# A change to a kernel

A Trainium2 kernel in raw Bass. Each change is traced through the code before it is run; then its result is given, and at the end why.

## The inputs

From the reference program:

~~~python
D_MODEL = 1024
BATCH = 1
SEQ = 512
DEPTH = 1
N_META = 16
D_MIX = 2 * D_MODEL
D_SSD = D_MIX // 2
SSD_HEAD_DIM = 64
SSD_HEADS = D_SSD // SSD_HEAD_DIM
SSD_GROUPS = 2
SSD_HEADS_PER_GROUP = SSD_HEADS // SSD_GROUPS
SSD_STATE = 128
SSD_CONV = 4
SSD_CHUNK = 256
D_XBC = D_SSD + 2 * SSD_GROUPS * SSD_STATE
D_S5 = D_MIX - D_SSD
S5_GROUP_WIDTH = 16
S5_GROUPS = D_S5 // S5_GROUP_WIDTH
S5_STATE = 64
D_FF = 4 * D_MODEL
D_IN_PROJ = D_SSD + D_XBC + SSD_HEADS + D_S5
NORM_EPS = 1e-5
DT_MIN = 0.001
DT_MAX = 0.1
_first_inputs = first_inputs
_narrow_inputs = first_inputs
DEPTH_2 = 2
CTX_LEN = 256
GRID_W = 64
CONV_DIM = 512
CONV_K = 31
NA_HEADS = 8
HEAD_DIM = 64
NA_DIM = NA_HEADS * HEAD_DIM
NA_KH_MAX = 8
NA_KW = 16
ROPE_THETA = 10000.0
FFN_DIM = 2816
FFN_CONV_K = 3
N_BRANCH = 2
EPS = 1e-6
GLU_END = 2 * CONV_DIM
QKV_END = GLU_END + 3 * NA_DIM
IN_DIM = QKV_END + N_BRANCH * D_MODEL
_drawn_inputs = setup_inputs
def setup_inputs(seed=0):
    out = dict(first_inputs(seed))
    for name, value in second_inputs(seed + 1).items():
        if name != "x":
            out[name + "_2"] = value
    return out
def setup_inputs(seed=0):
    import zlib
    import numpy as np
    out = dict(_drawn_inputs(seed))
    spreads = {}
    factors = {'lam_re': 6.675,
     'ctx_2': 2.748,
     'norm1_g_2': 8.0,
     'conv_dw_b_2': 8.0,
     'conv_ln_g_2': 8.0,
     'conv_ln_b_2': 8.0,
     'na_rpb_2': 8.0,
     'norm2_g_2': 6.392,
     'ffn_dw_b_2': 6.896,
     'final_norm_g_2': 2.837}
    for name, (base, spread) in spreads.items():
        noise = np.random.default_rng([zlib.crc32(name.encode()), seed]).standard_normal(out[name].shape)
        drawn = base * np.exp(spread * noise) if base else spread * noise
        out[name] = jnp.asarray(drawn.astype(out[name].dtype))
    for name, factor in factors.items():
        out[name] = (out[name] * factor).astype(out[name].dtype)
    return out
~~~

## The kernel

This version passes the check below. Parts that the changes do not touch are left out, as marked.

~~~python
import math
import numpy as np
import concourse.bass as bass
import concourse.mybir as mybir
from concourse.alu_op_type import AluOpType as ALU
F32 = mybir.dt.float32
F32R = mybir.dt.float32r
ACT = mybir.ActivationFunctionType
AX = mybir.AxisListType
P = 128
DM = 1024
NT = DM // P
SEQ, N_META = 512, 16
TM = SEQ + N_META
# ... lines 15 to 17 left out
CHUNK = 128
# ... lines 19 to 31 left out
FF2_TILES = 22
# ... lines 33 to 37 left out
R = 4
CREDIT = 4
U_U, U_DT, U_XBC, U_Z = 0, 8, 9, 21
U_OUT1, U_GLU, U_OUT2, U_FF = 29, 37, 53, 61
N_B1 = U_FF + 4 * 16
N_ADA = 2 * 48
U_ADA = U_GLU + R
N_LAYER = 20 + 24 + 8 + 16 + 8 + 16 + 8 + 12 + 8
N_UNITS = N_B1 + 3 * N_LAYER + 8
# ... lines 47 to 62 left out
NCONST = 1664 + NCH * CHUNK
class Steps:
    def __init__(self, sem, names, first=0):
        self.sem, self.names, self.n = sem, names, len(names)
# ... lines 67 to 71 left out
    def credit(self, eng):
        eng.nop().then_inc(self.sem, CREDIT * self.n)
    def past(self, step, i=0, back=0):
        return (i + (self.first + CREDIT - back)) * self.n + self.names.index(step) + 1
def build(nc, A, out):
# ... lines 77 to 80 left out
    def sem(name):
        return nc.alloc_semaphore(name)
# ... lines 83 to 90 left out
    O_H, O_HC, O_X = 48 * K, 64 * K, 72 * K
    res = at("res", [P, NT, SEQ], O_H)
# ... lines 93 to 96 left out
    O_HH = O_X + 2 * XB
    O_HL = O_HH + 16 * K
    hhi = at("hhi", [P, NT, SEQ], O_HH, F32R)
    hlo = at("hlo", [P, NT, SEQ], O_HL, F32R)
    O_C = O_HL + 16 * K
    cst = at("cst", [P, NCONST], O_C)
    O_V = O_C + NCONST * 4
    vec = at("vec", [P, NVEC], O_V)
    O_M = O_V + NVEC * 4
    mod = at("mod", [P, 2, 48, 2], O_M)
    cs = at("cs", [P, 8, 2], O_M + 768)
# ... lines 108 to 111 left out
    SC = O_KC + 8 * K
    ps = nc.alloc_psum_tensor("ps", [P, 8, 512], F32)
    ident = cst[:, CONST["ident"]:CONST["ident"] + P]
    ones = cst[:, CONST["ones"]:CONST["ones"] + P]
    ones512 = cst[:, CONST["ones512"]:CONST["ones512"] + P]
    tri = cst[:, CONST["tri"]:CONST["tri"] + P]
    rot = cst[:, CONST["rot"]:CONST["rot"] + P]
    cosT = cst[:, CONST["cos"]:CONST["cos"] + SEQ]
    sinT = cst[:, CONST["sin"]:CONST["sin"] + SEQ]
    keep = cst[0:16, CONST["keep"]:CONST["keep"] + NCH * CHUNK]
    def col(name, k=0):
        return vec[:, bass.ds(VEC[name][0] + k, 1)]
    def colr(name, n, k=0):
        return vec[:, VEC[name][0] + k:VEC[name][0] + k + n]
    landed = [sem(f"w_landed{s}") for s in range(R)]
    hi_done = [sem(f"w_hi{s}") for s in range(R)]
# ... lines 128 to 134 stand in the diff
        return g % R, g // R + i * rb
    def raw_round(g, i=0, rb=0):
        return slot(g, i, rb)[1] + (N_ADA // R if g >= U_ADA else 0)
    def loop(eng, n, body):
        if n == 1:
            body(0)
        else:
            with eng.Fori(0, n) as i:
                body(i)
    def acc(s, T):
# ... lines 145 to 147 left out
    def split_hi(act, g, i=0, rb=0):
        if g >= N_UNITS:
            return
        s, rnd = slot(g, i, rb)
        act.wait_ge(landed[s], (raw_round(g, i, rb) + 1) * 16)
        act.wait_ge(unit_done[s], rnd + 1)
        act.activation(whi[:, s], wraw[:, s], ACT.Copy).then_inc(hi_done[s], 1)
# ... lines 155 to 157 left out
        s, rnd = slot(g, i, rb)
        pool.wait_ge(hi_done[s], rnd + 1)
        pool.tensor_tensor(wlo[:, s], wraw[:, s], whi[:, s].bitcast(F32), ALU.subtract).then_inc(lo_done[s], 1)
    def pool_units(pool, U, n, per=4):
        def body(i):
            for j in range(per):
                split_lo(pool, U + j + R, i, per // R)
        loop(pool, n, body)
    def act_units(act, U, n, per=4):
        def body(i):
            for j in range(per):
                split_hi(act, U + j + R, i, per // R)
        loop(act, min(n, (N_UNITS - R - U) // per), body)
# ... lines 171 to 174 left out
    def hi_split(pe, g, i, rb):
        pe.wait_ge(hi_done[slot(g, i, rb)[0]], slot(g, i, rb)[1] + 1)
    def lo_split(pe, g, i, rb):
        pe.wait_ge(lo_done[slot(g, i, rb)[0]], raw_round(g if g < U_GLU else g + R, i, rb) + (1 if g < U_GLU else 0))
    def pe_unit(pe, g, i, rb, xh, xl, T, nk=8, dual=False, wide=False, c0=0):
        s, rnd = slot(g, i, rb)
        hi_split(pe, g, i, rb)
        pe.wait_ge(acc_free[s], rnd + 1)
# ... lines 183 to 187 left out
        for kt in range(nk):
# ... lines 189 to 191 left out
        for kt in range(nk):
            last = product(wlo, xh, kt, False, kt % 4 == 3 if dual else kt == nk - 1)
        last.then_inc(unit_done[s], 1)
    def pe_quad(pe, g, i, rb, xh, xl, T, nk=8, hi=None, lo=None, wide=False, c0=0):
        tail = nk - 2
        def product(j, w, x, kt, start=False, stop=False):
# ... lines 198 to 201 left out
        for kt in range(tail):
            if hi is not None:
                hi(pe, kt)
            for j in range(R):
                if kt == 0:
                    hi_split(pe, g + j, i, rb)
                    pe.wait_ge(acc_free[slot(g + j, i, rb)[0]], slot(g + j, i, rb)[1] + 1)
# ... lines 209 to 216 left out
        for j in range(R):
# ... lines 218 to 225 left out
            last.then_inc(unit_done[slot(g + j, i, rb)[0]], 1)
    def read_out(g, i=0, rb=0, back=0):
        return slot(g, i, rb)[1] + 2 - back
    def all_freed(eng, U):
        for s in range(R):
            eng.wait_ge(acc_free[s], (U - 1 - s) // R + 2 if U > s else 1)
    NS = SC + 32 * K
    nsq = at("nsq", [P, 2, TM], NS)
    nacc = at("nacc", [P, TM], NS + 8 * TM)
    nrs = at("nrs", [P, TM], NS + 12 * TM)
    ntt = at("ntt", [P, 2, TM], NS + 16 * TM)
    nst = at("nst", [P, 2, 5], NS + 24 * TM)
    n_sq, n_acc, n_sum, n_root, n_rec, n_row, n_t, n_hi, n_lo, n_fin = (
        steps("norm_square", "sq"), steps("norm_squares_added", "acc"), steps("norm_sum", "sum"),
        steps("norm_root", "root"), steps("norm_reciprocal", "rec"), steps("norm_row", "row"),
        steps("norm_scaled", "t"), steps("norm_hi", "hi"),
# ... lines 242 to 254 stand in the diff
            ins = act.activation(nst[:, 0, 0:T // P], ps[:, 6, 0:T // P], ACT.Sqrt, bias=col(eps))
        if tail:
            ins = act.activation(nst[0:tail, 0, T // P:T // P + 1], ps[0:tail, 6, T // P:T // P + 1], ACT.Sqrt, bias=col(eps)[0:tail])
# ... lines 258 to 261 left out
        if split:
            for kt in range(NT):
                act.wait_ge(n_t.sem, n_t.past("t", hi_before[n] + kt))
                b = shift(kt) if shift else 0.0
                act.activation((dst or (xhi, xlo))[0][:, kt, 0:T], ntt[:, kt % 2, 0:T], ACT.Identity, bias=b).then_inc(n_hi.sem, 1)
    def norm_pe(pe, n, T):
        pe.wait_ge(n_acc.sem, n_acc.past("acc", n * NT + NT - 1))
        for j, w in token_tiles(T):
            last = pe.matmul(ps[0:w, 6, j:j + 1], nacc[:, j * P:j * P + w], ones[:, 0:1], start=True, stop=True)
        last.then_inc(n_sum.sem, 1)
        pe.wait_ge(n_rec.sem, n_rec.past("rec", n))
        for j, w in token_tiles(T):
            for lo, hi in [(j * P, j * P + w)] if T <= 512 or j != 2 else [(256, 264), (264, 384)]:
                bank, at0 = (7, 0) if T <= 512 else (6, 0) if lo < HALF else (7, HALF)
                last = pe.matmul(ps[:, bank, lo - at0:hi - at0], nst[0:w, 1, j:j + 1].to_broadcast([w, P]),
# ... lines 277 to 290 stand in the diff
            ins = dve.reciprocal(nst[:, 1, 0:T // P], nst[:, 0, 0:T // P])
        if tail:
            ins = dve.reciprocal(nst[0:tail, 1, T // P:T // P + 1], nst[0:tail, 0, T // P:T // P + 1])
# ... lines 294 to 300 left out
        if not split:
            for kt in range(NT):
                dve.scalar_tensor_tensor(src(kt), src(kt), gain(kt), r, ALU.mult, ALU.mult).then_inc(n_fin.sem, 1)
            dve.drain()
            return
        yhi, ylo = dst or (xhi, xlo)
        h0 = hi_before[n]
        t = lambda kt: ntt[:, kt % 2, 0:T]
        def scaled(kt):
            dve.scalar_tensor_tensor(t(kt), src(kt), gain(kt), r, ALU.mult, ALU.mult).then_inc(n_t.sem, 1)
        scaled(0)
        for kt in range(NT):
# ... lines 313 to 320 left out
    NORM = {"mix": 0, "ssd": 1, "s5": 2, "mlp": 3, "final1": 4, "c0a": 5, "c0b": 6, "l0a": 7, "l0b": 8,
# ... lines 322 to 326 left out
    def normed(name):
        return dict(hi=lambda pe, kt: pe.wait_ge(n_hi.sem, n_hi.past("hi", hi_before[NORM[name]] + kt)),
                    lo=lambda pe, kt: pe.wait_ge(n_lo.sem, n_lo.past("lo", hi_before[NORM[name]] + kt)))
    TB = O_KC
    xin = at("xin", [P, NT, TM], O_HH)
# ... lines 332 to 350 left out
        pe_quad(pe, U_U, 0, 0, xhi, xlo, TM, wide=True, **normed("mix"))
        loop_u(U_U + R, 1, TM)
        pe_unit(pe, U_DT, 0, 0, xhi, xlo, TM, wide=True)
        loop_u(U_XBC, 3, TM)
        loop_u(U_Z, 2, SEQ, N_META)
    def proj_act(act):
        def u_body(i):
            for j in range(4):
                s, rnd = slot(U_U + j, i, 1)
                act.wait_ge(unit_done[s], rnd + 2)
                act.activation(flat(uT[:, i * 4 + j], TM), acc(s, TM), ACT.Copy).then_inc(acc_free[s], 1)
                split_hi(act, U_U + j + R, i, 1)
        loop(act, 2, u_body)
        s, rnd = slot(U_DT)
        act.wait_ge(unit_done[s], rnd + 2)
        act.activation(flat(dtx[:, :], TM), ps[0:16, 2 * s:2 * s + 2, 0:HALF], ACT.Identity, bias=col("dtb")[0:16]).then_inc(acc_free[s], 1)
        act.activation(sp1[:, 0:1], col("alog")[0:16], ACT.Exp).then_inc(s_dta.sem, 1)
# ... lines 368 to 371 left out
        act.activation(dty[:, :], dty[:, :], ACT.Ln, bias=1.0).then_inc(s_dta.sem, 1)
        act.wait_ge(s_cz, 1)
        def x_body(i):
            for j in range(4):
                m = i * 4 + j
                s, rnd = slot(U_XBC + j, i, 1)
                act.wait_ge(unit_done[s], rnd + 2)
                act.wait_ge(s_conv.sem, s_conv.past("conv", m, 2))
                act.activation(flat(cin[:, j % 2, 3:3 + TM], TM), acc(s, TM), ACT.Copy).then_inc(acc_free[s], 1)
                split_hi(act, U_XBC + j + R, i, 1)
                act.wait_ge(s_conv.sem, s_conv.past("conv", m))
                act.activation(xbc[:, m, FRONT:], cac[:, j % 2], ACT.Silu).then_inc(s_xbc.sem, 1)
        loop(act, 3, x_body)
        def z_body(i):
            for j in range(4):
                s, rnd = slot(U_Z + j, i, 1)
                act.wait_ge(unit_done[s], rnd + 2)
                act.activation(zs[:, i * 4 + j], acc(s, SEQ), ACT.Silu).then_inc(acc_free[s], 1)
                split_hi(act, U_Z + j + R, i, 1)
        loop(act, 2, z_body)
    def proj_dve(dve):
# ... lines 393 to 395 left out
        dve.wait_ge(acc_free[U_DT % R], U_DT // R + 2)
# ... lines 397 to 407 left out
        def body(i):
            for j in range(4):
                m = i * 4 + j
                dve.wait_ge(acc_free[(U_XBC + j) % R], read_out(U_XBC + j, i, 1))
                dve.wait_ge(s_xbc.sem, s_xbc.past("x", m, 2))
                o = cac[:, j % 2]
                dve.tensor_scalar(o, cin[:, j % 2, 0:TM], col("cw0", m), col("cb", m), ALU.mult, ALU.add)
                for k in range(1, 4):
                    dve.drain()
                    ins = dve.scalar_tensor_tensor(o, cin[:, j % 2, k:k + TM], col(f"cw{k}", m), o, ALU.mult, ALU.add)
                ins.then_inc(s_conv.sem, 1)
                dve.drain()
        loop(dve, 3, body)
    s_cs = sem("silu_c")
# ... lines 422 to 463 left out
    Y = at("Y", [P, NT, NCH * CHUNK], O_HC)
# ... lines 465 to 510 left out
        def body(c):
            act.wait_ge(d_p.sem, d_p.past("bc", c))
            act.wait_ge(d_v.sem, d_v.past("state", c, 1))
            act.activation(eb[:, :], bc, ACT.Exp).then_inc(d_a.sem, 1)
            act.wait_ge(d_v.sem, d_v.past("dl", c))
            act.activation(wd[:, :], wd[:, :], ACT.Exp).then_inc(d_a.sem, 1)
            act.activation(dte[:, :], dte[:, :], ACT.Exp).then_inc(d_a.sem, 1)
        loop(act, NCH, body)
    def ssd_pool(pool):
        def body(c):
            pool.wait_ge(d_a.sem, d_a.past("e", c))
            pool.wait_ge(d_v.sem, d_v.past("xc", c))
            pool.wait_ge(d_p.sem, d_p.past("y", c, 1))
            for g in range(2):
                h = slice(8 * g, 8 * g + 8)
                ins = pool.tensor_tensor(ce[:, h], eb[:, h], xc[:, 10 + g].unsqueeze(1).to_broadcast([P, 8, CHUNK]), ALU.mult)
            ins.then_inc(d_g.sem, 1)
        loop(pool, NCH, body)
    def ssd_dve(dve):
        s, rnd = slot(U_Z + 7)
        dve.wait_ge(unit_done[s], rnd + 2)
        dve.memset(st[:, :], 0.0)
        dve.wait_ge(s_xbc.sem, s_xbc.past("x", XBC_TILES - 1))
        def body(c):
# ... lines 535 to 561 left out
            for m in range(8):
                ins = dve.scalar_tensor_tensor(Y[:, m, t], xc[:, m], col("dskip", m),
# ... lines 564 to 573 left out
        dve.tensor_tensor(Y[:, :, CHUNK:], Y[:, :, CHUNK:], zs[:, :], ALU.mult).then_inc(s_yg.sem, 1)
        dve.drain()
    s_yg = steps("ssd_gated", "gated")
    ysrc = lambda kt: Y[:, kt, CHUNK:]
# ... lines 578 to 597 stand in the diff
    ba = at("ba", [P, 2, 4, LB, 16], Z1 + 26112)
    bat = at("bat", [P, 2, 4, P], Z1 + 30208)
    mt = at("mt", [P, 8, P], Z1 + 34304)
# ... lines 601 to 603 left out
    us = at("us", [P, TM], Z2)
# ... lines 605 to 640 left out
    def s5_param_act(act):
        act.wait_ge(s_5in, 48)
        act.wait_ge(s_yg.sem, s_yg.past("gated"))
# ... lines 644 to 649 left out
        act.activation(q(CN), q(Q1), ACT.Sin, bias=col("halfpi"), scale=-1.0).then_inc(e_pa.sem, 1)
    def s5_param_dve(dve):
        dve.wait_ge(s_5in, 48)
        s, rnd = slot(U_OUT1 + 7)
        dve.wait_ge(unit_done[s], rnd + 2)
# ... lines 655 to 703 left out
        for k in range(3):
            src = (q(CN), q(SN)) if k == 0 else (q(E8), q(E8 + 1))
# ... lines 706 to 721 left out
    def s5_dve(dve):
        def body(i):
# ... lines 724 to 790 left out
            dve.tensor_tensor(hlo[:, i], yg[:, :], hhi[:, i].bitcast(F32), ALU.subtract).then_inc(f_v.sem, 1)
            dve.drain()
        loop(dve, NT, body)
    def s5_pe(pe):
        pe.wait_ge(s_m0, 1)
        all_freed(pe, U_GLU)
        def body(i):
# ... lines 798 to 832 left out
            pe.wait_ge(f_v.sem, f_v.past("sp", i))
# ... lines 834 to 850 left out
    def s5_act(act):
        act.wait_ge(s_m0, 1)
        def body(i):
# ... lines 854 to 873 left out
            act.activation(hhi[:, i], yg[:, :], ACT.Copy).then_inc(f_a.sem, 1)
            ada_act(act, i)
        loop(act, NT, body)
    sgl = at("sgl", [P, 2, SEQ], SC + 16 * K)
# ... lines 878 to 903 stand in the diff
        def chunk(c):
            pe_quad(pe, U_FF, c, 4, xhi, xlo, SEQ, **normed("mlp"))
            for j in range(4):
                pe_unit(pe, U_FF + 4 + j, c, 4, xhi, xlo, SEQ)
            pe_quad(pe, U_FF + 8, c, 4, hhi, hlo, SEQ, hi=lambda pe, kt: pe.wait_ge(m_h.sem, m_h.past("hi", c * 8 + kt)),
                    lo=lambda pe, kt: pe.wait_ge(m_l.sem, m_l.past("lo", c * 8 + kt)))
            for j in range(4):
                pe_unit(pe, U_FF + 12 + j, c, 4, hhi, hlo, SEQ)
        loop(pe, 4, chunk)
    def mlp_act(act):
        act.wait_ge(n_hi.sem, n_hi.past("hi", hi_before[NORM["mlp"]] + NT - 1))
        def chunk(c):
            for m in range(8):
                s, rnd = slot(U_FF + m, c, 4)
                act.wait_ge(unit_done[s], rnd + 2)
                act.wait_ge(m_v.sem, m_v.past("v", c * 8 + m, 2))
                ins = act.activation(rl[:, m % 2], ps[:, s, :], ACT.Relu)
                ins.then_inc(acc_free[s], 1)
# ... lines 922 to 930 stand in the diff
                dve.wait_ge(acc_free[(U_FF + m) % R], read_out(U_FF + m, c, 4))
                dve.wait_ge(m_h.sem, m_h.past("hi", c * 8 + m, 2))
                dve.tensor_tensor(rv[:, m % 2], rl[:, m % 2], rl[:, m % 2], ALU.mult).then_inc(m_v.sem, 1)
                dve.wait_ge(m_h.sem, m_h.past("hi", c * 8 + m))
# ... lines 935 to 947 stand in the diff
    pex = at("pex", [P, 2, SEQ], O_HH)
    pT = at("pT", [P, 2, SEQ], O_HH + 4 * K)
# ... lines 950 to 974 left out
    U_KV = N_B1 + 2 * N_LAYER
    class Pass:
        def __init__(self, key, layer, lat, U):
# ... lines 978 to 983 stand in the diff
            def s(name, *names, passes):
                if name not in shared:
# ... lines 986 to 992 left out
            self.c_v = s("conv_v", "acc", "cen", "t", "lo", passes=1)
            self.c_a, self.c_p = s("conv_a", "sq", "root", "y", "hi", passes=1), s("conv_p", "mu", "var", passes=1)
# ... lines 995 to 1003 left out
        def src(self, kt):
            return self.res[:, kt, 0:self.T]
        def gain(self, k):
            return lambda kt: gm[:, self.l, k, kt, self.ci:self.ci + 1]
        def modv(self, part):
            return lambda kt: mod[:, self.l, bass.ds(part * 8 + kt, 1), self.ci]
        def norm(self, k):
            return NORM[f"{self.key}{'ab'[k]}"]
# ... lines 1012 to 1015 left out
    def inproj_pe(pe, p, glu=True):
# ... lines 1017 to 1021 left out
        if glu:
# ... lines 1023 to 1027 left out
            def rotate(i, m, j):
                pe.wait_ge(acc_free[(Uq + j) % R], read_out(Uq + j, i, 1))
# ... lines 1030 to 1033 left out
        for j in range(4):
            pe_unit(pe, Uv + j, 0, 0, xhi, xlo, p.T)
            pe.wait_ge(acc_free[(Uv + j) % R], read_out(Uv + j))
# ... lines 1037 to 1041 left out
    def inproj_act(act, p, glu=True):
        T = p.T
        if glu:
            def gb(i):
                for j in range(2):
# ... lines 1047 to 1049 left out
                    act.wait_ge(unit_done[s], rnd + 2)
                    act.wait_ge(acc_free[(p.U + 2 * j) % R], read_out(p.U + 2 * j, i, 1, 1))
                    act.activation(gs[:, j, 0:T], ps[:, s, 0:T], ACT.Sigmoid).then_inc(acc_free[s], 1)
                    split_hi(act, p.U + 2 * j + 1 + R, i, 1)
            loop(act, 2, gb)
            def qb(i):
                for j in range(4):
                    s, rnd = slot(p.U + 8 + j, i, 1)
                    act.wait_ge(unit_done[s], rnd + 2)
# ... lines 1059 to 1061 left out
                    ins.then_inc(acc_free[s], 1)
# ... lines 1063 to 1065 left out
        else:
            for j in range(4):
                s, rnd = slot(p.U + j)
                act.wait_ge(unit_done[s], rnd + 2)
# ... lines 1070 to 1072 left out
                ins.then_inc(acc_free[s], 1)
                split_hi(act, p.U + j + R)
            Uv = p.U + 4
        for j in range(4):
            s, rnd = slot(Uv + j)
            act.wait_ge(unit_done[s], rnd + 2)
# ... lines 1079 to 1082 left out
            ins.then_inc(acc_free[s], 1)
            split_hi(act, Uv + j + R)
    def inproj_dve(dve, p, glu=True):
        T = p.T
        if glu:
            dve.memset(ub[:, :, 0:PADT], 0.0)
            dve.memset(ub[:, :, PADT + T:2 * PADT + T], 0.0)
            def gb(i):
                for j in range(2):
                    m = i * 2 + j
                    s, rnd = slot(p.U + 2 * j, i, 1)
                    dve.wait_ge(unit_done[s], rnd + 2)
                    dve.wait_ge(acc_free[(p.U + 2 * j + 1) % R], read_out(p.U + 2 * j + 1, i, 1))
                    ins = dve.tensor_tensor(ub[:, m, PADT:PADT + T], ps[:, s, 0:T], gs[:, j, 0:T], ALU.mult)
                    ins.then_inc(acc_free[s], 1)
# ... lines 1098 to 1122 left out
        else:
            for m in range(8 if glu else 4):
                dve.wait_ge(acc_free[(p.U + (8 if glu else 0) + m) % R], read_out(p.U + (8 if glu else 0) + m))
# ... lines 1126 to 1143 left out
    def conv_pool(pool, p):
        T, l = p.T, p.l
        pool.wait_ge(acc_free[(p.U + 6) % R], read_out(p.U + 6))
# ... lines 1147 to 1163 left out
    def conv_dve(dve, p):
        T, l = p.T, p.l
# ... lines 1166 to 1177 left out
        ins = dve.tensor_tensor(cn_(p), co[:, :, 0:T], ps[:, 7, 0:T].unsqueeze(1).to_broadcast([P, 4, T]), ALU.subtract)
        ins.then_inc(p.c_v.sem, 1)
        dve.wait_ge(p.c_a.sem, p.c_a.past("sq"))
# ... lines 1181 to 1193 left out
        dve.tensor_tensor(hlo[:, 0:4, 0:T], cn_(p), hhi[:, 0:4, 0:T].bitcast(F32), ALU.subtract).then_inc(p.c_lo.sem, 1)
    def cn_(p):
        return cn[:, :, 0:p.T]
    def conv_act(act, p):
        T, l = p.T, p.l
        act.wait_ge(p.c_v.sem, p.c_v.past("cen"))
        act.activation(lsq[:, :, 0:T], cn_(p), ACT.Square).then_inc(p.c_a.sem, 1)
        act.wait_ge(p.c_p.sem, p.c_p.past("var"))
        act.activation(lrs[:, 0:T], ps[:, 7, 0:T], ACT.Sqrt, bias=col("eps6")).then_inc(p.c_a.sem, 1)
# ... lines 1203 to 1207 left out
        act.activation(hhi[:, 0:4, 0:T], cn_(p), ACT.Copy).then_inc(p.c_a.sem, 1)
    def conv_pe(pe, p):
        T = p.T
        pe.wait_ge(p.c_v.sem, p.c_v.past("acc"))
# ... lines 1212 to 1268 left out
    def attn_act(act, p):
# ... lines 1270 to 1272 left out
        def body(hp):
            if p.lat:
                act.wait_ge(p.a_max.sem, p.a_max.past("max", hp * n, 1))
                act.dma_start(biasb[:, :], A["attn_bias"][p.l, hp]).then_inc(s_bias, 16)
            def exps(u):
                act.wait_ge(p.a_max.sem, p.a_max.past("max", hp * n + u))
                act.wait_ge(p.a_out.sem, p.a_out.past("out", hp * n + u, 4))
                act.activation(pex[:, u % 2, 0:W], ps[:, 4 + u % 2, 0:W], ACT.Exp, bias=sm[:, 0, u % 4:u % 4 + 1],
                               accum_out=sm[:, 1, u % 4:u % 4 + 1]).then_inc(p.a_exp.sem, 1)
            exps(0)
            for u in range(n):
                if u + 1 < n:
                    exps(u + 1)
                act.wait_ge(p.a_turn.sem, p.a_turn.past("turned", hp * n + u))
                act.wait_ge(p.a_pv.sem, p.a_pv.past("values", hp * n + u, 2))
                act.activation(pT[:, u % 2, 0:W], ps[:, 6 + u % 2, 0:W], ACT.Copy).then_inc(p.a_pt.sem, 1)
        loop(act, 4, body)
        for m in range(4):
            act.wait_ge(p.o_p.sem, p.o_p.past("t", m))
            src = ps[:, 6 + m % 2, 0:p.T]
            o = hhi[:, 4 + m, 0:p.T]
            act.activation(grid(o) if p.lat else o, bycol(src) if p.lat else src, ACT.Copy).then_inc(p.o_a.sem, 1)
    def attn_dve(dve, p):
# ... lines 1296 to 1339 left out
        for m in range(4):
# ... lines 1341 to 1343 left out
            src = ps[:, 6 + m % 2, 0:p.T]
            o, h = hlo[:, 4 + m, 0:p.T], hhi[:, 4 + m, 0:p.T].bitcast(F32)
            if p.lat:
                o, h, src = grid(o), grid(h), bycol(src)
            dve.tensor_tensor(o, src, h, ALU.subtract).then_inc(p.o_v.sem, 1)
# ... lines 1349 to 1351 left out
    def gates_act(act, p):
        def body(i):
            for j in range(4):
                s, rnd = slot(p.U + 20 + j, i, 1)
                act.wait_ge(unit_done[s], rnd + 2)
                act.activation(gt[:, i * 4 + j, 0:p.T], ps[:, s, 0:p.T], ACT.Sigmoid).then_inc(acc_free[s], 1)
                split_hi(act, p.U + 20 + j + R, i, 1)
# ... lines 1359 to 1363 left out
        def body(i):
            for j in range(4):
                m = i * 4 + j
                split_hi(act, p.U + 36 + j + R, i, 1)
                act.wait_ge(p.m_v.sem, p.m_v.past("v", m))
                act.activation(mhi[:, m, 0:p.T], mv[:, j % 2, 0:p.T], ACT.Copy).then_inc(p.m_h.sem, 1)
        loop(act, 2, body)
    def merge_dve(dve, p):
        T = p.T
        all_freed(dve, p.U + 36)
        def body(i):
            for j in range(4):
                m = i * 4 + j
                s, rnd = slot(p.U + 36 + j, i, 1)
                dve.wait_ge(unit_done[s], rnd + 2)
                gc, ga = gt[:, m, 0:T], gt[:, m + NT, 0:T]
                dve.tensor_tensor(gc, ps[:, s, 0:T], gc, ALU.mult)
                dve.tensor_tensor(ga, ps[:, s + R, 0:T], ga, ALU.mult).then_inc(acc_free[s], 1)
                dve.drain()
                v = mv[:, j % 2, 0:T]
                dve.tensor_tensor(v, gc, ga, ALU.add).then_inc(p.m_v.sem, 1)
                dve.wait_ge(p.m_h.sem, p.m_h.past("hi", m))
                dve.tensor_tensor(mlo[:, m, 0:T], v, mhi[:, m, 0:T].bitcast(F32), ALU.subtract).then_inc(p.m_v.sem, 1)
        loop(dve, 2, body)
    def ffn_units(p):
        U = p.U + 52
        for t0, n in CHUNKS2:
            yield U, U + 2 * n, t0, n
            U += 2 * n + 8
    def ffn_pe(pe, p):
        for U, D, t0, n in ffn_units(p):
# ... lines 1395 to 1398 left out
            add_pe(pe, D, 2, hhi, hlo, p.T, n, hi=lambda pe, kt: pe.wait_ge(p.f_h.sem, p.f_h.past("hi", t0 + kt)),
                   lo=lambda pe, kt: pe.wait_ge(p.f_v.sem, p.f_v.past("lo", t0 + kt)))
    def ffn_act(act, p):
        T, l = p.T, p.l
        for U, D, t0, n in ffn_units(p):
            def body(i):
                for j in range(2):
                    t = i * 2 + (t0 + j)
                    for k, name in enumerate("ag"):
                        s, rnd = slot(U + 2 * j + k, i, 1)
                        act.wait_ge(unit_done[s], rnd + 2)
                        act.wait_ge(p.f_v.sem, p.f_v.past("h", t, 2))
                        act.activation(fa[:, j, k, 0:T], ps[:, s, 0:T], ACT.Identity,
                                                 scale=col(f"fw1{l}", t + 22 * k), bias=col(f"fb{l}", t + 22 * k)).then_inc(p.f_a.sem, 1)
                        split_hi(act, U + 2 * j + k + R, i, 1)
                    act.wait_ge(acc_free[(U + 2 * j + 1) % R], read_out(U + 2 * j + 1, i, 1))
                    act.activation(fs[:, j, 0, 0:T], fa[:, j, 1, 0:T], ACT.Silu).then_inc(p.f_h.sem, 1)
# ... lines 1416 to 1422 stand in the diff
            def body(i):
                for j in range(2):
                    t = i * 2 + (t0 + j)
                    for k, name in enumerate("ag"):
                        s = slot(U + 2 * j + k)[0]
                        dve.wait_ge(p.f_a.sem, p.f_a.past(name, t))
                        o = fa[:, j, k]
                        dve.scalar_tensor_tensor(o[:, 1:T], ps[:, s, 0:T - 1], col(f"fw0{l}", t + 22 * k), o[:, 1:T], ALU.mult, ALU.add)
                        dve.drain()
                        ins = dve.scalar_tensor_tensor(o[:, 0:T - 1], ps[:, s, 1:T], col(f"fw2{l}", t + 22 * k), o[:, 0:T - 1], ALU.mult, ALU.add)
                        ins.then_inc(acc_free[s], 1)
                    dve.wait_ge(p.f_h.sem, p.f_h.past("silu", t))
                    dve.tensor_tensor(fs[:, j, 1, 0:T], fs[:, j, 0, 0:T], fa[:, j, 0, 0:T], ALU.mult).then_inc(p.f_v.sem, 1)
                    dve.wait_ge(p.f_h.sem, p.f_h.past("hi", t))
# ... lines 1437 to 1468 stand in the diff
        @setup.gpsimd
        def _(pool):
            for s in every_steps:
                s.credit(pool)
            for s in range(R):
                pool.nop().then_inc(unit_done[s], 1)
                pool.nop().then_inc(acc_free[s], 1)
            pool.nop().then_inc(f_d, 128)
# ... lines 1477 to 1485 stand in the diff
                    sp.wait_ge(lo_done[s], raw_round(g, i, rb))
                sp.dma_start(wraw[:, s], A["stream"][row]).then_inc(landed[s], 16)
            def segment(g, row, n):
                loop(sp, n // R, lambda i: [load(g + j, i * R + (row + j), i, 1) for j in range(R)])
# ... lines 1490 to 1494 left out
            def ada(i):
                for j in range(R):
                    s, rnd = slot(U_ADA + j, i, 1)
                    sp.wait_ge(lo_done[s], rnd)
                    sp.dma_start(wraw[:, s], A["w_ada"][i * R + j]).then_inc(landed[s], 16)
            loop(sp, N_ADA // R, ada)
            segment(U_ADA, U_ADA, N_B1 - U_ADA)
            segment(N_B1, N_B1, N_LAYER)
# ... lines 1503 to 1505 left out
            sp.wait_ge(n_fin.sem, n_fin.past("fin", 2 * NT - 1))
            sp.dma_start(out, res[:, :]).then_inc(s_out, 16)
            sp.wait_ge(s_out, 16)
        @block.tensor
        def _(pe):
            pe.wait_ge(s_cst, 32)
# ... lines 1512 to 1523 left out
            add_pe(pe, U_OUT2, 2, xhi, xlo, SEQ, **normed("s5"))
            norm_pe(pe, NORM["mlp"], SEQ)
            mlp_pe(pe)
            norm_pe(pe, NORM["final1"], SEQ)
            for p in passes:
                full = p.key != "c1"
# ... lines 1530 to 1537 left out
                           lo=lambda pe, kt: pe.wait_ge(p.m_v.sem, p.m_v.past("lo", kt)))
                    norm_all("pe", p, 1)(pe)
                    ffn_pe(pe, p)
# ... lines 1541 to 1558 stand in the diff
            act.dma_start(d5[:, :], A["s5_d"]).then_inc(s_5in, 16)
            act_units(act, U_OUT1, 2)
# ... lines 1561 to 1571 stand in the diff
                norm_all("act", p, 0)(act)
                inproj_act(act, p, full)
                if full:
                    attn_act(act, p)
# ... lines 1576 to 1592 stand in the diff
            s5_param_dve(dve)
            s5_dve(dve)
# ... lines 1595 to 1601 stand in the diff
            dve.drain()
            for p in passes:
                full = p.key != "c1"
                norm_all("dve", p, 0)(dve)
                inproj_dve(dve, p, full)
                if full:
# ... lines 1608 to 1614 stand in the diff
        @block.gpsimd
        def _(pool):
            for g in range(R):
# ... lines 1618 to 1623 left out
            pool_units(pool, U_GLU, (N_B1 - U_GLU) // R)
            for p in passes:
                if p.key == "c1":
                    pool_units(pool, p.U, 2)
                else:
                    pool_units(pool, p.U, 5)
                    conv_pool(pool, p)
                    pool_units(pool, p.U + 20, 24 if p is passes[-1] else 25)
def consts():
# ... lines 1633 to 1703 left out
        for t0, n in CHUNKS2:
# ... lines 1705 to 1717 left out
    for name, key in (("g_mix", "g_mix"), ("cb", "conv_b"), ("g_ssd", "g_ssd"), ("b_glu", "b_glu"), ("g_s5", "g_s5"), ("g_mlp", "g_mlp")):
# ... lines 1719 to 1774 left out
def kernel(**inputs):
# ... lines 1776 to 1779 left out
    A = {k: nc.dram_tensor(k, v.shape, F32, kind="ExternalInput").ap() for k, v in arrays.items()}
# ... lines 1781 to 1785 left out
~~~

## The check

Each version is built for the chip and then run in the instruction-level simulator with its race detector on. The run must end, and the outputs must be finite and agree with the reference within bounds. A version can fail by a data race, a semaphore race, a deadlock, NaN or inf, wrong values, a read of memory that it has not written, or a refusal by the build. The simulator fills memory that was never written with NaN and refuses most reads of bytes that still belong to an earlier tile.

## Change 1, to the kernel above

~~~diff
--- before.py
+++ after.py
@@ -128,7 +128,7 @@
     lo_done = [sem(f"w_lo{s}") for s in range(R)]
     unit_done = [sem(f"unit_done{s}") for s in range(R)]
     acc_free = [sem(f"acc_free{s}") for s in range(R)]
-    s_in = sem("inputs_landed")
+    s_in = [sem(f"inputs_landed{h}") for h in range(4)]
     s_cst = sem("const_landed")
     s_out = sem("out_landed")
     def slot(g, i=0, rb=0):
@@ -242,13 +242,22 @@
         steps("norm_lo", "lo"), steps("norm_in_place", "fin"))
     def token_tiles(T):
         return [(j, min(P, T - j * P)) for j in range(-(-T // P))]
-    def norm_act(act, n, src, T, eps, ready=None, split=True, shift=None, dst=None):
-        for kt in range(NT):
-            if ready is not None:
-                ready(act, kt)
-            if kt >= 2 or n:
-                act.wait_ge(n_acc.sem, n_acc.past("acc", n * NT + kt - 2))
-            act.activation(nsq[:, kt % 2, 0:T], src(kt), ACT.Square).then_inc(n_sq.sem, 1)
+    def norm_square(act, n, kt, src, T, ready):
+        ready(act, kt)
+        if kt >= 2 or n:
+            act.wait_ge(n_acc.sem, n_acc.past("acc", n * NT + kt - 2))
+        act.activation(nsq[:, kt % 2, 0:T], src(kt), ACT.Square).then_inc(n_sq.sem, 1)
+    def norm_add(dve, n, kt, T):
+        a = nacc[:, 0:T]
+        dve.wait_ge(n_sq.sem, n_sq.past("sq", n * NT + kt))
+        if kt == 0:
+            if n:
+                dve.wait_ge(n_sum.sem, n_sum.past("sum", n - 1))
+            dve.tensor_copy(a, nsq[:, 0, 0:T]).then_inc(n_acc.sem, 1)
+        else:
+            dve.drain()
+            dve.tensor_tensor(a, a, nsq[:, kt % 2, 0:T], ALU.add).then_inc(n_acc.sem, 1)
+    def norm_act(act, n, T, eps, split=True, shift=None, dst=None):
         act.wait_ge(n_sum.sem, n_sum.past("sum", n))
         tail = T % P
         if T > P:
@@ -277,14 +286,6 @@
                                  ident[0:w, lo - j * P:hi - j * P], start=True, stop=True)
         last.then_inc(n_row.sem, 1)
     def norm_dve(dve, n, src, T, gain, split=True, shift=None, dst=None):
-        a = nacc[:, 0:T]
-        for kt in range(NT):
-            dve.wait_ge(n_sq.sem, n_sq.past("sq", n * NT + kt))
-            if kt == 0:
-                dve.tensor_copy(a, nsq[:, 0, 0:T]).then_inc(n_acc.sem, 1)
-            else:
-                dve.drain()
-                dve.tensor_tensor(a, a, nsq[:, kt % 2, 0:T], ALU.add).then_inc(n_acc.sem, 1)
         dve.wait_ge(n_root.sem, n_root.past("root", n + (1 if n else 0)))
         tail = T % P
         if T > P:
@@ -578,20 +579,31 @@
     def add_pe(pe, U, n, xh, xl, T, nk=8, hi=None, lo=None):
         pe_quad(pe, U, 0, 0, xh, xl, T, nk, hi=hi, lo=lo)
         loop(pe, n - 1, lambda i: [pe_unit(pe, U + R + j, i, 1, xh, xl, T, nk) for j in range(4)])
+    def add_unit_dve(dve, g, i, rb, m, dst, T, gate=None):
+        s, rnd = slot(g, i, rb)
+        dve.wait_ge(unit_done[s], rnd + 2)
+        d = dst[:, m, 0:T]
+        if gate is None:
+            ins = dve.tensor_tensor(d, d, ps[:, s, 0:T], ALU.add)
+        else:
+            ins = dve.scalar_tensor_tensor(d, ps[:, s, 0:T], gate(m), d, ALU.mult, ALU.add)
+        ins.then_inc(acc_free[s], 1)
     def add_dve(dve, U, n, dst, T, gate=None):
-        def body(i):
-            for j in range(4):
-                s, rnd = slot(U + j, i, 1)
-                dve.wait_ge(unit_done[s], rnd + 2)
-                m = i * 4 + j
-                d = dst[:, m, 0:T]
-                if gate is None:
-                    ins = dve.tensor_tensor(d, d, ps[:, s, 0:T], ALU.add)
-                else:
-                    ins = dve.scalar_tensor_tensor(d, ps[:, s, 0:T], gate(m), d, ALU.mult, ALU.add)
-                ins.then_inc(acc_free[s], 1)
-        loop(dve, n, body)
+        loop(dve, n, lambda i: [add_unit_dve(dve, U + j, i, 1, i * 4 + j, dst, T, gate) for j in range(4)])
         dve.drain()
+    def add_norm_dve(dve, U, n, dst, T, gate=None):
+        for m in range(NT):
+            add_unit_dve(dve, U + m, 0, 0, m, dst, T, gate)
+            if m:
+                norm_add(dve, n, m - 1, T)
+        norm_add(dve, n, NT - 1, T)
+    def add_norm_act(act, U, n, src, T):
+        added = lambda e, kt: e.wait_ge(acc_free[(U + kt) % R], read_out(U + kt))
+        for m in range(NT):
+            split_hi(act, U + m + R)
+            if m:
+                norm_square(act, n, m - 1, src, T, added)
+        norm_square(act, n, NT - 1, src, T, added)
     Z1, Z2, ZB = O_HC, SC + 4 * NT * TM, O_KC
     ej = at("ej", [P, 2, NPAIR, NB], Z1)
     cab = at("cab", [P, 2, 4, 2, 9, 16], Z1 + 16896)
@@ -878,26 +890,33 @@
     s5o = at("s5o", [P, NT, SEQ], SC)
     def glu_act(act):
         act.wait_ge(f_v.sem, f_v.past("lo", NT - 1))
-        def body(i):
-            for j in range(2):
-                split_hi(act, U_GLU + 2 * j + R, i, 1)
-                s, rnd = slot(U_GLU + 2 * j + 1, i, 1)
-                act.wait_ge(unit_done[s], rnd + 2)
-                act.wait_ge(acc_free[(U_GLU + 2 * j) % R], read_out(U_GLU + 2 * j, i, 1, 1))
-                act.activation(sgl[:, j], ps[:, s, :], ACT.Sigmoid, bias=col("b_glu", i * 2 + j + 8)).then_inc(acc_free[s], 1)
-                split_hi(act, U_GLU + 2 * j + 1 + R, i, 1)
-        loop(act, 4, body)
+        n = NORM["s5"]
+        out_done = lambda e, kt: e.wait_ge(acc_free[(U_GLU + 2 * kt) % R], read_out(U_GLU + 2 * kt))
+        src = lambda kt: s5o[:, kt]
+        for m in range(NT):
+            g = U_GLU + 2 * m
+            split_hi(act, g + R)
+            s, rnd = slot(g + 1)
+            act.wait_ge(unit_done[s], rnd + 2)
+            act.wait_ge(acc_free[g % R], read_out(g, 0, 0, 1))
+            act.activation(sgl[:, m % 2], ps[:, s, :], ACT.Sigmoid, bias=col("b_glu", m + 8)).then_inc(acc_free[s], 1)
+            split_hi(act, g + 1 + R)
+            if m:
+                norm_square(act, n, m - 1, src, SEQ, out_done)
+        norm_square(act, n, NT - 1, src, SEQ, out_done)
     def glu_dve(dve):
-        def body(i):
-            for j in range(2):
-                s, rnd = slot(U_GLU + 2 * j, i, 1)
-                dve.wait_ge(unit_done[s], rnd + 2)
-                dve.wait_ge(acc_free[(U_GLU + 2 * j + 1) % R], read_out(U_GLU + 2 * j + 1, i, 1))
-                ins = dve.scalar_tensor_tensor(s5o[:, i * 2 + j], ps[:, s, :], col("b_glu", i * 2 + j), sgl[:, j], ALU.add, ALU.mult)
-                ins.then_inc(acc_free[s], 1)
-            dve.drain()
-        loop(dve, 4, body)
+        for m in range(NT):
+            g = U_GLU + 2 * m
+            s, rnd = slot(g)
+            dve.wait_ge(unit_done[s], rnd + 2)
+            dve.wait_ge(acc_free[(g + 1) % R], read_out(g + 1))
+            ins = dve.scalar_tensor_tensor(s5o[:, m], ps[:, s, :], col("b_glu", m), sgl[:, m % 2], ALU.add, ALU.mult)
+            ins.then_inc(acc_free[s], 1)
+            if m:
+                norm_add(dve, NORM["s5"], m - 1, SEQ)
+        norm_add(dve, NORM["s5"], NT - 1, SEQ)
     rl = at("rl", [P, 2, SEQ], SC)
+    LAST = 3
     m_v, m_h, m_l = steps("mlp_square", "v"), steps("mlp_hi", "hi"), steps("mlp_lo", "lo")
     rv = at("rv", [P, 2, SEQ], SC + 4 * K)
     def mlp_pe(pe):
@@ -922,9 +941,12 @@
                 split_hi(act, U_FF + m + R, c, 4)
                 act.wait_ge(m_v.sem, m_v.past("v", c * 8 + m))
                 act.activation(hhi[:, m], rv[:, m % 2], ACT.Copy).then_inc(m_h.sem, 1)
-            for m in range(8):
-                split_hi(act, U_FF + 8 + m + R, c, 4)
-        loop(act, 4, chunk)
+            if c is not LAST:
+                for m in range(8):
+                    split_hi(act, U_FF + 8 + m + R, c, 4)
+        loop(act, LAST, chunk)
+        chunk(LAST)
+        add_norm_act(act, N_B1 - 8, NORM["final1"], lambda kt: res[:, kt], SEQ)
     def mlp_dve(dve):
         def chunk(c):
             for m in range(8):
@@ -935,13 +957,13 @@
                 dve.tensor_tensor(hlo[:, m], rv[:, m % 2], hhi[:, m].bitcast(F32), ALU.subtract).then_inc(m_l.sem, 1)
                 if m % 2:
                     dve.drain()
-            for m in range(8):
-                s, rnd = slot(U_FF + 8 + m, c, 4)
-                dve.wait_ge(unit_done[s], rnd + 2)
-                ins = dve.tensor_tensor(res[:, m], res[:, m], ps[:, s, :], ALU.add)
-                ins.then_inc(acc_free[s], 1)
-            dve.drain()
-        loop(dve, 4, chunk)
+            if c is not LAST:
+                for m in range(8):
+                    add_unit_dve(dve, U_FF + 8 + m, c, 4, m, res, SEQ)
+                dve.drain()
+        loop(dve, LAST, chunk)
+        chunk(LAST)
+        add_norm_dve(dve, N_B1 - 8, NORM["final1"], res, SEQ)
     qT = at("qT", [P, 4, SEQ], SC)
     kT = at("kT", [P, 4, 6 * P], SC + 8 * K)
     vT = at("vT", [P, 6, CONV], SC + 20 * K)
@@ -978,6 +1000,7 @@
             self.key, self.l, self.lat, self.U = key, layer, lat, U
             self.bias0 = 64 * layer
             self.T = SEQ if lat else CTX
+            self.after = {"l0": "l1a", "l1": "final2"}.get(key)
             self.res = res if lat else resc
             self.ci = 0 if lat else 1
             full, nu = self.U != U_KV, 4 * 2 * (4 if lat else 2)
@@ -1416,7 +1439,10 @@
                     act.wait_ge(p.f_v.sem, p.f_v.past("h", t))
                     act.activation(hhi[:, i * 2 + j, 0:T], fs[:, j, 1, 0:T], ACT.Copy).then_inc(p.f_h.sem, 1)
             loop(act, n // 2, body)
-            act_units(act, D, 2)
+            if p.after is None or t0 + n < FF2_TILES:
+                act_units(act, D, 2)
+            else:
+                add_norm_act(act, D, NORM[p.after], p.src, T)
     def ffn_dve(dve, p, last=False):
         T, l = p.T, p.l
         for U, D, t0, n in ffn_units(p):
@@ -1437,32 +1463,33 @@
                     h = i * 2 + j
                     dve.tensor_tensor(hlo[:, h, 0:T], fs[:, j, 1, 0:T], hhi[:, h, 0:T].bitcast(F32), ALU.subtract).then_inc(p.f_v.sem, 1)
             loop(dve, n // 2, body)
-            add_dve(dve, D, 2, p.res, T, gate=p.modv(5))
+            if p.after is None or t0 + n < FF2_TILES:
+                add_dve(dve, D, 2, p.res, T, gate=p.modv(5))
+            else:
+                add_norm_dve(dve, D, NORM[p.after], p.res, T, gate=p.modv(5))
     passes = [Pass("c0", 0, False, N_B1), Pass("l0", 0, True, N_B1 + N_LAYER),
               Pass("c1", 1, False, U_KV), Pass("l1", 1, True, U_KV + 8)]
     assert N_UNITS == U_KV + 8 + N_LAYER
-    added = {"c0b": N_B1 + 44, "c1a": N_B1 + N_LAYER - 8, "l0b": N_B1 + N_LAYER + 44,
-             "l1a": U_KV - 8, "l1b": U_KV + 8 + 44}
     s_x = sem("x_landed")
     s_c = sem("ctx_landed")
-    def ready_of(name):
-        def ready(eng, kt):
-            if name == "c0a":
-                eng.wait_ge(s_c, 16)
-            elif name == "l0a":
-                eng.wait_ge(n_fin.sem, n_fin.past("fin", NT - 1))
-            else:
-                eng.wait_ge(acc_free[(added[name] + kt) % R], read_out(added[name] + kt))
-        return ready
+    SUMS = {"c0a": lambda e, kt: e.wait_ge(s_c, 16),
+            "l0a": lambda e, kt: e.wait_ge(n_fin.sem, n_fin.past("fin", NT - 1)),
+            "c1a": lambda e, kt: e.wait_ge(acc_free[(N_B1 + N_LAYER - 8 + kt) % R], read_out(N_B1 + N_LAYER - 8 + kt))}
     def norm_all(eng, p, k):
         name = p.key + "ab"[k]
         n = NORM[name]
         shift = p.modv(3 * k)
-        if eng == "act":
-            return lambda act: norm_act(act, n, p.src, p.T, "eps6", ready_of(name), True, shift)
-        if eng == "pe":
-            return lambda pe: norm_pe(pe, n, p.T)
-        return lambda dve: norm_dve(dve, n, p.src, p.T, p.gain(k), True, shift)
+        def act_part(act):
+            if name in SUMS:
+                for kt in range(NT):
+                    norm_square(act, n, kt, p.src, p.T, SUMS[name])
+            norm_act(act, n, p.T, "eps6", True, shift)
+        def dve_part(dve):
+            if name in SUMS:
+                for kt in range(NT):
+                    norm_add(dve, n, kt, p.T)
+            norm_dve(dve, n, p.src, p.T, p.gain(k), True, shift)
+        return {"act": act_part, "pe": lambda pe: norm_pe(pe, n, p.T), "dve": dve_part}[eng]
     g1 = lambda name: (lambda kt: colr(name, 1, kt))
     rsrc = lambda kt: res[:, kt]
     with nc.Block() as setup:
@@ -1477,9 +1504,9 @@
     with nc.Block() as block:
         @block.sync
         def _(sp):
-            sp.dma_start(xin[:, :], A["x0T"]).then_inc(s_in, 16)
+            for h in range(4):
+                sp.dma_start(xin[:, 2 * h:2 * h + 2], A["x0T"][:, 2 * h:2 * h + 2]).then_inc(s_in[h], 16)
             sp.dma_start(vec[:, :], A["vecs"]).then_inc(s_cst, 16)
-            sp.dma_start(cst[:, :], A["consts"]).then_inc(s_cst, 16)
             def load(g, row, i=0, rb=0):
                 s = g % R
                 if g >= R:
@@ -1541,18 +1568,22 @@
             norm_pe(pe, NORM["final2"], SEQ)
         @block.scalar
         def _(act):
-            act.wait_ge(s_cst, 32)
-            act.activation(cs[:, :], colr("c", 16).rearrange("p (k c) -> p k c", c=2), ACT.Silu).then_inc(s_cs, 1)
-            act.wait_ge(s_in, 16)
-            norm_act(act, NORM["mix"], lambda kt: xin[:, kt], TM, "eps5")
+            act.dma_start(cst[:, :], A["consts"]).then_inc(s_cst, 16)
+            for kt in range(NT):
+                norm_square(act, NORM["mix"], kt, lambda kt: xin[:, kt], TM, lambda e, kt: e.wait_ge(s_in[kt // 2], 16))
             for g in range(R):
                 split_hi(act, g)
+            act.wait_ge(s_cst, 32)
+            norm_act(act, NORM["mix"], TM, "eps5")
+            act.activation(cs[:, :], colr("c", 16).rearrange("p (k c) -> p k c", c=2), ACT.Silu).then_inc(s_cs, 1)
             proj_act(act)
             ssd_act(act)
             act.wait_ge(d_p.sem, d_p.past("y", NCH - 1))
             act.wait_ge(d_v.sem, d_v.past("state", NCH - 1))
             act.dma_start(res[:, :], A["x0T"][:, :, N_META:]).then_inc(s_x, 16)
-            norm_act(act, NORM["ssd"], ysrc, SEQ, "eps5", ready=lambda e, kt: e.wait_ge(s_yg.sem, s_yg.past("gated")), dst=(hhi, hlo))
+            for kt in range(NT):
+                norm_square(act, NORM["ssd"], kt, ysrc, SEQ, lambda e, kt: e.wait_ge(s_yg.sem, s_yg.past("gated")))
+            norm_act(act, NORM["ssd"], SEQ, "eps5", dst=(hhi, hlo))
             act.wait_ge(n_lo.sem, n_lo.past("lo", 2 * NT - 1))
             act.dma_start(pm[:, 0:3], A["s5_lam"]).then_inc(s_5in, 16)
             act.dma_start(bc5[:, :], A["s5_bc"]).then_inc(s_5in, 16)
@@ -1561,11 +1592,11 @@
             s5_param_act(act)
             s5_act(act)
             glu_act(act)
-            norm_act(act, NORM["s5"], lambda kt: s5o[:, kt], SEQ, "eps5", ready=lambda e, kt: e.wait_ge(acc_free[(U_GLU + 2 * kt) % R], read_out(U_GLU + 2 * kt)))
-            act_units(act, U_OUT2, 2)
-            norm_act(act, NORM["mlp"], rsrc, SEQ, "eps5", ready=lambda e, kt: e.wait_ge(acc_free[(U_OUT2 + kt) % R], read_out(U_OUT2 + kt)))
+            norm_act(act, NORM["s5"], SEQ, "eps5")
+            add_norm_act(act, U_OUT2, NORM["mlp"], rsrc, SEQ)
+            norm_act(act, NORM["mlp"], SEQ, "eps5")
             mlp_act(act)
-            norm_act(act, NORM["final1"], rsrc, SEQ, "eps5", ready=lambda e, kt: e.wait_ge(acc_free[(N_B1 - 8 + kt) % R], read_out(N_B1 - 8 + kt)), split=False)
+            norm_act(act, NORM["final1"], SEQ, "eps5", split=False)
             act.dma_start(resc[:, :], A["ctxT"]).then_inc(s_c, 16)
             for p in passes:
                 full = p.key != "c1"
@@ -1576,17 +1607,20 @@
                     gates_act(act, p)
                     conv_act(act, p)
                     merge_act(act, p)
-                    act_units(act, p.U + 44, 2)
+                    add_norm_act(act, p.U + 44, p.norm(1), p.src, p.T)
                     norm_all("act", p, 1)(act)
                     ffn_act(act, p)
-            norm_act(act, NORM["final2"], rsrc, SEQ, "eps6", ready=lambda e, kt: e.wait_ge(acc_free[(N_UNITS - 8 + kt) % R], read_out(N_UNITS - 8 + kt)), split=False)
+            norm_act(act, NORM["final2"], SEQ, "eps6", split=False)
         @block.vector
         def _(dve):
+            for kt in range(NT):
+                norm_add(dve, NORM["mix"], kt, TM)
             dve.wait_ge(s_cst, 32)
-            dve.wait_ge(s_in, 16)
             norm_dve(dve, NORM["mix"], lambda kt: xin[:, kt], TM, g1("g_mix"))
             proj_dve(dve)
             ssd_dve(dve)
+            for kt in range(NT):
+                norm_add(dve, NORM["ssd"], kt, SEQ)
             norm_dve(dve, NORM["ssd"], ysrc, SEQ, g1("g_ssd"), dst=(hhi, hlo))
             dve.wait_ge(s_x, 16)
             add_dve(dve, U_OUT1, 2, res, SEQ)
@@ -1595,7 +1629,7 @@
             ada_dve(dve)
             glu_dve(dve)
             norm_dve(dve, NORM["s5"], lambda kt: s5o[:, kt], SEQ, g1("g_s5"))
-            add_dve(dve, U_OUT2, 2, res, SEQ)
+            add_norm_dve(dve, U_OUT2, NORM["mlp"], res, SEQ)
             norm_dve(dve, NORM["mlp"], rsrc, SEQ, g1("g_mlp"))
             mlp_dve(dve)
             norm_dve(dve, NORM["final1"], rsrc, SEQ, g1("g_final"), split=False)
@@ -1608,7 +1642,7 @@
                     attn_dve(dve, p)
                     conv_dve(dve, p)
                     merge_dve(dve, p)
-                    add_dve(dve, p.U + 44, 2, p.res, p.T, gate=p.modv(2))
+                    add_norm_dve(dve, p.U + 44, p.norm(1), p.res, p.T, gate=p.modv(2))
                     norm_all("dve", p, 1)(dve)
                     ffn_dve(dve, p)
             norm_dve(dve, NORM["final2"], rsrc, SEQ, g1("gf2"), split=False)
~~~

### Trace

1. Hunks in order.
   - `s_in` becomes four semaphores.
   - `norm_act` and `norm_dve` lose their squaring and adding loops, which become `norm_square` (writes `nsq`, increments `n_sq`) and `norm_add` (writes `nacc`, increments `n_acc`, new wait on `n_sum`).
   - `add_unit_dve`, `add_norm_dve` and `add_norm_act` interleave residual adds with squares (`dst`, `ps` banks 0–3, `acc_free`).
   - `glu_act` and `glu_dve` are unrolled and carry the squares of norm "s5".
   - `mlp_act` and `mlp_dve` peel chunk `LAST = 3`, carrying norm "final1".
   - `Pass.after` maps "l0" to "l1a" and "l1" to "final2"; `ffn_act` and `ffn_dve` use it.
   - `ready_of` is replaced by `SUMS` for c0a, l0a and c1a.
   - `x0T` is loaded in four pieces; `cst` loads from the ACT queue.
   - The ACT and DVE main sequences are rearranged.

2. Start-up. Piece h writes `xin[:, 2h:2h+2]` and raises `s_in[h]` by 16. Square kt waits `s_in[kt // 2]`: kt 0 uses h 0, kt 3 uses h 1, kt 7 uses h 3. DVE later reads all of `xin` after its `n_root` wait, which follows every square. `s_cst` is raised 16 from SP and 16 from ACT, and every printed wait is 32, the total of both. The Trainium skill warns that an intermediate count of two DMAs on one semaphore says nothing; only the full sum is waited for here. The early squares use no column of `vec`; `col(eps)` is read after `act.wait_ge(s_cst, 32)`.

3. `nacc` reuse. Could `tensor_copy(a, nsq[:, 0, 0:T])` overwrite rows PE still sums for the norm before? The line `dve.wait_ge(n_sum.sem, n_sum.past("sum", n - 1))` closes it, since the increment sits on PE's last summing matmul. `nsq` has two slots: square kt waits for the add of kt−2, and for kt = 0 with n = 2 that is step 14, norm 1's kt = 6, the last user of slot 0.

4. GLU by hand, U_GLU = 37. m = 0: g = 37, slot 1, gate unit 38 in slot 2. m = 2: g = 41, slot 1; ACT waits `read_out(41, 0, 0, 1)` = 10+2−1 = 11, which is the count after unit 37 is read, so `sgl[:, 0]` is free. m = 7: g = 51, slot 3. Square m−1 waits `read_out(U_GLU + 2*kt)`, raised by the DVE instruction that wrote `s5o[:, kt]`. The removed `dve.drain()` after the pairs: `norm_add(…, NT-1)` drains after the last `s5o` write, ahead of `norm_dve`. No fault there.

5. MLP peel. `loop(act, LAST, chunk)` passes a loop register for three trips, where `c is not LAST` is true; `chunk(LAST)` passes the integer 3. Its down units start at 61+8+48 = 117 = N_B1−8 (N_B1 = 125). `split_hi(N_B1-8+m+R)` names the same slots and rounds as the removed calls. ACT square m−1 needs DVE add m−1; DVE add m needs PE unit m, whose high half ACT made four steps earlier. No cycle in isolation.

6. `add_norm_dve` before `norm_dve`: add 7, then `norm_add` 6 drains and `norm_add` 7 drains, so the residual write is finished before `src(7)` is read. Where `mhi`, `mlo`, `gt` and `mv` lie is left out, so overlap of the earlier squares with the reads of them cannot be settled.

7. Do squares still run in the order of norm numbers? Every count is `n * NT + kt` on a single running semaphore, so the norm numbers must follow execution order. `NORM` prints c0a 5, c0b 6, l0a 7, l0b 8; the rest is left out, and the diff does not alter it. The pass order is c0, l0, c1, l1. In the earlier version each pass squares its own norm "a" in `norm_all`, so after l0b (8) the next squares were c1a, then l1a. Its `norm_act` for kt = 0 waited `n_acc.past("acc", n*8 - 2)` with 9·8 = 72 adds made. With n = 10 for c1a that would be index 78, never reached, and the passing version would have hung. Hence c1a = 9 and l1a = 10 by the code's own counting.

8. The new order. Pass l0 has `after = "l1a"`, so on its last chunk (`t0 + n` = 22) `ffn_act` calls `add_norm_act(act, D, NORM["l1a"], …)`. That is inside pass l0, before pass c1. c1a's squares and adds are issued only in c1's `norm_all`, later on both queues. So the squares of norm 10 come ahead of those of norm 9.

9. Values at that point, credits aside. `n_acc` has 9·8 = 72 increments. ACT performs the splits for m = 0 and 1, then `norm_square(10, kt=0)`: the wait on `acc_free` is met by DVE's add 0, then `act.wait_ge(n_acc.sem, n_acc.past("acc", 10*8 + 0 - 2))` asks for step index 78, that is 79 increments. The constant `first + CREDIT` shifts the target, and the setup credit covers `CREDIT`; neither supplies seven adds. Increments 73 to 79 can come only from `norm_add` on DVE.

10. DVE meanwhile does add 0 and add 1, then `norm_add(10, 0)`: `n_sq.past("sq", 80)` needs 81 squares, and ACT has made 72. Its further wait, `n_sum.past("sum", 9)`, needs c1a's PE sum. DVE cannot reach c1a's adds until this returns, and ACT cannot reach c1a's squares. Each waits on the other in its own program order; no third engine increments `n_sq` or `n_acc` in the printed code apart from the setup credit.

11. The other early norms of the passes: c0b, l0b and l1b are squared within their own pass, next in number. "final2" after l1 follows l1b directly. Only l1a jumps over c1a.

12. Weighing. The stall at the end of pass l0 holds on every schedule, because it depends on counts alone. The unseen overlaps of step 6 are only possible, not shown. The forecast is a run that never ends, with ACT on `n_acc` and DVE on `n_sq`.

Verdict before the run: it deadlocks (chance of passing: 4 in 100).

### Result

The version deadlocked.

~~~text
DeadlockException: Deadlock detected!
simulate(): machine quiescent with 7 timeline(s) still parked — deadlock:
  Core 0: ACT waits for DVE, DVE waits for ACT.
  The program has branches, so an instruction said to be still to come may never run.
  Core 0: ACT is stuck at I-13119 (Activation, kernel.py:249): norm_squares_added (Sem127) is 76 and must be >= 83. DVE I-18444 (TensorCopy, kernel.py:256) would add 1, but comes 1 instruction after I-18443, where DVE is stuck; 31 more instructions would add to it.
  Core 0: DVE is stuck at I-18443 (EventSemaphore, just before kernel.py:256): norm_square (Sem126) is 76 and must be >= 85. ACT I-13119 (Activation, kernel.py:249) would add 1, but ACT is stuck at it; 31 more instructions would add to it.
  Core 0: PL is stuck at I-20359 (TensorTensor, kernel.py:160): w_hi3 (Sem107) is 90 and must be >= 91. ACT I-13122 (Activation, kernel.py:154) would add 1, but comes 2 instructions after I-13119, where ACT is stuck; 16 more instructions would add to it.
  Core 0: SP is stuck at I-20513 (FusedRegOps, just before kernel.py:1514): w_lo3 (Sem111) is 114 and must be >= 115. PL I-20359 (TensorTensor, kernel.py:160) adds 1 on each pass of its loop, and PL is stuck in that loop at I-20359; 3 more instructions would add to it.
  Core 0: PE is stuck at I-7503 (EventSemaphore, just before kernel.py:186): w_hi3 (Sem107) is 90 and must be >= 91. ACT I-13122 (Activation, kernel.py:154) would add 1, but comes 2 instructions after I-13119, where ACT is stuck; 16 more instructions would add to it.
~~~

## Trying a fix

Steps 8 to 10 found this. With the setup credit, ACT's 76 on norm_squares_added is 72 adds and its 83 is index 78; DVE's 85 on norm_square is index 80. `nacc` is single, so l1a's sums must follow c1a's: defer them, keep the rest.

~~~diff
--- before.py
+++ after.py
@@ -1001,5 +1001,5 @@
             self.bias0 = 64 * layer
             self.T = SEQ if lat else CTX
-            self.after = {"l0": "l1a", "l1": "final2"}.get(key)
+            self.after = {"l1": "final2"}.get(key)
             self.res = res if lat else resc
             self.ci = 0 if lat else 1
@@ -1475,5 +1475,6 @@
     SUMS = {"c0a": lambda e, kt: e.wait_ge(s_c, 16),
             "l0a": lambda e, kt: e.wait_ge(n_fin.sem, n_fin.past("fin", NT - 1)),
-            "c1a": lambda e, kt: e.wait_ge(acc_free[(N_B1 + N_LAYER - 8 + kt) % R], read_out(N_B1 + N_LAYER - 8 + kt))}
+            "c1a": lambda e, kt: e.wait_ge(acc_free[(N_B1 + N_LAYER - 8 + kt) % R], read_out(N_B1 + N_LAYER - 8 + kt)),
+            "l1a": lambda e, kt: e.wait_ge(acc_free[(U_KV - 8 + kt) % R], read_out(U_KV - 8 + kt))}
     def norm_all(eng, p, k):
         name = p.key + "ab"[k]
~~~

Pass l0 now ends with `act_units` and `add_dve`, and the squares of c1a and l1a run in their own passes, 9 before 10, so index 78 is already counted and PE sums c1a before `nacc` is reused. The wait on `U_KV - 8 + kt` is the one that passed before. The early squares of c0b and l0b ran before the stall; those of l1b and final2 have not, and a fault there could still show. Chance of passing: 88 in 100.

The patched version passed the check.

The run confirms that the deadlock is gone and that the squares of l1b and final2, not reached in the run of change 1, raise nothing; the patched version was not run on a chip. The patch cures the fault by putting the squares and adds of step indices 72 to 79 (c1a) before those of 80 to 87 (l1a). It gives up the overlap of l1a's squares with the last residual adds of pass l0, and keeps the rest of the change.

## Why change 1 failed

The fault is `self.after = {"l0": "l1a", "l1": "final2"}.get(key)`. The rule comes from the code: the waits take a step's index as its place in a cumulative count, so the steps must run in the order of their indices. Before the change each norm's squares ran in its own `norm_all` or `norm_act`, in the same order as its sums.

A chip would hang as well, since the waits are unsatisfiable in program order, which the Trainium skill's page on debugging hangs lists as a cause (not run).

The trace in hindsight. The forecast of the trace was right, and steps 7 to 10 decided it.

Step 7 inferred c1a = 9 and l1a = 10 from the old wait in the passing code, because those `NORM` entries are left out; the 83 and 85 of the message confirm n = 10. Step 6 left the overlap with `mhi`, `mlo`, `gt` and `mv` open. The patched version keeps `add_norm_act(act, p.U + 44, p.norm(1), p.src, p.T)` and its run raised nothing, so the doubt is answered for the simulator only.

To carry over. When work counted on one running semaphore is moved, list its step indices (here `n * NT + kt`) in the new program order on each engine. Check that none overtakes a lower index still to come, or renumber the steps and their waits to match the new order.
